# A change to a kernel

A Trainium2 kernel in raw Bass. Each change is traced through the code before it is run; then its result is given, and at the end why.

## The inputs

From the reference program:

~~~python
D_MODEL = 1024
BATCH = 1
SEQ = 512
DEPTH = 1
CTX_LEN = 256
GRID_W = 64
N_SUBLAYERS = 3
D_FF = 2816
FFN_HALF = 0.5
GLA_HEADS = 4
GLA_DK = 64
GLA_DV = 128
GLA_GATE_RANK = 16
GLA_GATE_NORMALIZER = 16.0
HGRN_HEADS = 4
HGRN_DK = 128
HGRN_DV = 128
GLA_QK = GLA_HEADS * GLA_DK
GLA_V = GLA_HEADS * GLA_DV
HGRN_K = HGRN_HEADS * HGRN_DK
HGRN_V = HGRN_HEADS * HGRN_DV
MIX_WIDTH = GLA_V + HGRN_V
IN_SPLITS = (GLA_QK, GLA_QK, GLA_V, GLA_V, GLA_GATE_RANK, GLA_GATE_RANK, HGRN_K, HGRN_K, HGRN_K, HGRN_V, HGRN_V)
IN_WIDTH = sum(IN_SPLITS)
CHUNK = 32
LN_EPS = 1e-5
NORM_EPS = 1e-6
POS_THETA = 10000.0
DN_ALPHA = (2.0 * DEPTH) ** 0.25
DN_BETA = (8.0 * DEPTH) ** -0.25
kernel_name = "hybrid_gla_hgrn2_dit_layer"
_drawn_inputs = setup_inputs
def setup_inputs(seed: int = 0) -> dict:
    key = jax.random.key(seed)
    ks = jax.random.split(key, 24)
    f32 = jnp.float32
    def w(k, shape, fan_in, scale=1.0):
        return jax.random.normal(k, shape, f32) * (scale * fan_in ** -0.5)
    def noise(k, shape, scale):
        return jax.random.normal(k, shape, f32) * scale
    n_mod = 3 * N_SUBLAYERS
    return {
        "x": jax.random.normal(ks[0], (BATCH, SEQ, D_MODEL), f32),
        "c": jax.random.normal(ks[1], (BATCH, D_MODEL), f32),
        "ctx": jax.random.normal(ks[2], (BATCH, CTX_LEN, D_MODEL), f32),
        "c_ctx": jax.random.normal(ks[3], (D_MODEL,), f32),
        "w_ada": w(ks[4], (DEPTH, D_MODEL, n_mod * D_MODEL), D_MODEL, 0.5),
        "b_ada": noise(ks[5], (DEPTH, n_mod * D_MODEL), 0.02),
        "ln_gain": 1.0 + noise(ks[6], (DEPTH, N_SUBLAYERS, D_MODEL), 0.05),
        "ln_bias": noise(ks[7], (DEPTH, N_SUBLAYERS, D_MODEL), 0.02),
        "ffn1_w_in": w(ks[8], (DEPTH, D_MODEL, 2 * D_FF), D_MODEL),
        "ffn1_w_out": w(ks[9], (DEPTH, D_FF, D_MODEL), D_FF, DN_BETA),
        "w_mix_in": w(ks[10], (DEPTH, D_MODEL, IN_WIDTH), D_MODEL),
        "gla_a2_fwd": w(ks[11], (DEPTH, GLA_GATE_RANK, GLA_QK), GLA_GATE_RANK),
        "gla_a2_bwd": w(ks[12], (DEPTH, GLA_GATE_RANK, GLA_QK), GLA_GATE_RANK),
        "gla_a_bias_fwd": noise(ks[13], (DEPTH, GLA_QK), 0.1),
        "gla_a_bias_bwd": noise(ks[14], (DEPTH, GLA_QK), 0.1),
        "hgrn_lb_logits": noise(ks[15], (2, DEPTH + 1, HGRN_K), 0.1),
        "gla_norm_gain": 1.0 + noise(ks[16], (DEPTH, GLA_DV), 0.05),
        "hgrn_norm_gain": 1.0 + noise(ks[17], (DEPTH, HGRN_DV), 0.05),
        "w_mix_out": w(ks[18], (DEPTH, MIX_WIDTH, D_MODEL), MIX_WIDTH, DN_BETA),
        "ffn2_w_in": w(ks[19], (DEPTH, D_MODEL, 2 * D_FF), D_MODEL),
        "ffn2_w_out": w(ks[20], (DEPTH, D_FF, D_MODEL), D_FF, DN_BETA),
    }
def setup_inputs(seed=0):
    import zlib
    import numpy as np
    out = dict(_drawn_inputs(seed))
    spreads = {}
    factors = {'ctx': 7.275,
     'c_ctx': 8.0,
     'b_ada': 5.222,
     'gla_a2_fwd': 3.587,
     'gla_a_bias_fwd': 8.0,
     'gla_a_bias_bwd': 8.0,
     'hgrn_lb_logits': 8.0,
     'gla_norm_gain': 8.0,
     'hgrn_norm_gain': 8.0}
    for name, (base, spread) in spreads.items():
        noise = np.random.default_rng([zlib.crc32(name.encode()), seed]).standard_normal(out[name].shape)
        drawn = base * np.exp(spread * noise) if base else spread * noise
        out[name] = jnp.asarray(drawn.astype(out[name].dtype))
    for name, factor in factors.items():
        out[name] = (out[name] * factor).astype(out[name].dtype)
    return out
~~~

## The kernel

This version passes the check below. Parts that the changes do not touch are left out, as marked.

~~~python
from contextlib import ExitStack
import concourse.bass as bass
from concourse import mybir
F32 = mybir.dt.float32
F32R = mybir.dt.float32r
I32 = mybir.dt.int32
ALU = mybir.AluOpType
ACT = mybir.ActivationFunctionType
P = 128
D = 1024
KT = D // P
FF = 2816
CTX, SEQ = 256, 512
TOK = CTX + SEQ
TC, TL = CTX // P, SEQ // P
TT = TC + TL
# ... lines 17 to 21 left out
ALPHA = 2.0 ** 0.25
# ... lines 23 to 26 left out
N_ROWS = 110
SLOT = 8 * 256
# ... lines 29 to 35 stand in the diff
    def __init__(self, sem, names_gla, names_hgrn):
        self.sem, self.names = sem, {"G": list(names_gla), "H": list(names_hgrn)}
        self.turn = 0
# ... lines 39 to 47 left out
        self.kind, self.turn = group[0], 0
# ... lines 49 to 67 left out
        for i, _, _ in heads_of(kind):
# ... lines 69 to 97 left out
        for i, _, _ in heads_of(kind):
# ... lines 99 to 101 left out
def build(nc, t, out):
    with ExitStack() as ctx:
        def sb(name, shape, dt=F32, where=ctx):
            return where.enter_context(nc.sbuf_tensor(name, shape, dt))
        def sem(name):
            return ctx.enter_context(nc.semaphore(name))
        h_hi = sb("h_hi", [P, KT, TOK], F32R)
        h_lo = sb("h_lo", [P, KT, TOK], F32R)
        xtok = sb("xtok", [P, TT, D])
# ... lines 111 to 114 left out
        gain_b, bias_b, xn = (work[:, i * D:(i + 1) * D] for i in range(3))
        hfull = work[:, 3 * D:4 * D].rearrange("p (k c) -> p k c", c=P)
        ident = sb("ident", [P, P])
# ... lines 118 to 121 left out
        scale1 = sb("scale1", [P, KT, 2])
        gate_w = sb("gate_w", [P, KT, 2])
        lb = sb("lb", [P, 2, HGRN_HEADS])
        lb1 = sb("lb1", [P, 2, HGRN_HEADS])
# ... lines 126 to 132 stand in the diff
        cmask = sb("cmask", [P, CPT])
        smask = sb("smask", [P, TOK], mybir.dt.bfloat16)
        amask = sb("amask", [P, 2, P], I32)
        attT = sb("attT", [P, 2, P])
        def ffn_set(where, tag, n_hidden, n):
# ... lines 138 to 149 stand in the diff
            qdec = [sb(f"qdec{d}", [P, SEQ], F32, s2) for d in range(2)]
            kinv = [sb(f"kinv{d}", [P, SEQ], F32, s2) for d in range(2)]
            tail = [sb(f"tail{d}", [P, TOK], F32, s2) for d in range(2)]
            vtok = [sb(f"vtok{i}", [P, TT, P], F32, s2) for i in range(2)]
# ... lines 154 to 158 left out
        with ExitStack() as s3:
            ffn2 = ffn_set(s3, "ffn2", max(FFN2_PARTS), n2)
        T = [work[:, i * TOK:(i + 1) * TOK] for i in range(5)]
        ctx_part = xtok[:, 0:TC, :].rearrange("p a b -> p (a b)")
# ... lines 163 to 165 left out
        yT1 = ffn1[2][:, :, :].rearrange("p k c -> p (k c)")
        prow = [yT1[:, i * 512:(i + 1) * 512] for i in range(TL)]
        pcol = yT1[:, TL * 512:(TL + 1) * 512]
# ... lines 169 to 175 stand in the diff
        s_loaded = [sem(f"slot{s}_loaded") for s in range(2)]
# ... lines 177 to 182 stand in the diff
        s_cols_ps = sem("cols_turned")
        s_cols = sem("cols_ready")
        s_silu_c = sem("silu_c_ready")
        s_lbe = sem("lb_exp_ready")
# ... lines 187 to 194 stand in the diff
        s_hhi = sem("h_hi_ready")
# ... lines 196 to 198 left out
        s_r = sem("residual_summed")
# ... lines 200 to 218 left out
        ffn_phases = {}
        pair, n_in, n_out = 0, 0, 0
        for name, parts in (("A", FFN1_PARTS), ("B", FFN1_PARTS), ("mix", None), ("F", FFN2_PARTS)):
            if parts is None:
# ... lines 223 to 225 left out
                continue
            first, ph = 0, []
            for n in parts:
                ph.append((n, first, pair, pair + n // 2, n_in, n_out))
                pair += n // 2 + 4
                n_in += n // 2
                n_out += 4
# ... lines 233 to 238 stand in the diff
            ph = ffn_phases[name]
            for j, (_, _, p_in, p_out, _, _) in enumerate(ph):
                y0_after[p_in] = y0_after[p_out] = n0
                y1_before[p_in] = y1_before[p_out] = n_1
                y0_wait[p_out] = [max(n0 - 2 + 2 * u, 0) if j == 0 else n0 for u in range(2)]
                y1_wait[p_out] = [max(n_1 - 2 + 2 * u, 0) if j else n_1 for u in range(2)]
                y0_wait[p_out][0] = max(n0 - 2, 0)
                y1_wait[p_out][0] = max(n_1 - 2, 0)
                if j == 0:
                    n0 += KT
# ... lines 249 to 251 left out
        pre_jobs = ([(tt, 0) for tt in range(TT)] + [(tt, 1) for tt in range(TT)]
                    + [(tt, 2) for tt in range(TC, TT)])
        post_jobs = [(tt, 0) for tt in range(TT)] + [(tt, s) for s in (1, 2) for tt in range(TC, TT)]
        w1i = t["ffn1_w_in"].rearrange("(k p) n -> p k n", p=P)
        w1o = t["ffn1_w_out"].rearrange("(k p) n -> p k n", p=P)
        w2i = t["ffn2_w_in"].rearrange("(k p) n -> p k n", p=P)
        w2o = t["ffn2_w_out"].rearrange("(k p) n -> p k n", p=P)
        wmi = t["w_mix_in"].rearrange("(k p) n -> p k n", p=P)
        wmo = t["w_mix_out"].rearrange("(k p) n -> p k n", p=P)
        wad = t["w_ada"].rearrange("(k p) n -> p k n", p=P)
# ... lines 262 to 268 left out
        @block.sync
# ... lines 270 to 280 stand in the diff
                            slot_free(s, p)
                            c0 = (first - 2 * p_in) * P + s * FF
# ... lines 283 to 290 stand in the diff
                            k0 = first + s * (n // 2)
                            for a, b in halves(n // 2):
# ... lines 293 to 300 stand in the diff
            sp.dma_start(rows[R_BADA:R_BADA + 72, :], t["b_ada"]).then_inc(s_const, 16)
            sp.dma_start(rows[R_GBIAS:R_GBIAS + 2, :], t["gla_a_bias_fwd"]).then_inc(s_const, 16)
            sp.dma_start(rows[R_GBIAS + 2:R_GBIAS + 4, :], t["gla_a_bias_bwd"]).then_inc(s_const, 16)
            sp.dma_start(rows[R_LB:R_LB + 16, :], t["hgrn_lb_logits"]).then_inc(s_const, 16)
            sp.dma_start(rows[R_GAIN:R_GAIN + 1, :], t["gla_norm_gain"]).then_inc(s_const, 16)
            sp.dma_start(rows[R_GAIN + 1:R_GAIN + 2, :], t["hgrn_norm_gain"]).then_inc(s_const, 16)
            sp.dma_start(rows[R_C:R_C + 8, :], t["c"]).then_inc(s_const, 16)
            sp.dma_start(rows[R_C + 8:R_C + 16, :], t["c_ctx"]).then_inc(s_const, 16)
            sp.dma_start(ident[:, :], t["k_ident"]).then_inc(s_const, 16)
            sp.dma_start(ones[:, :], t["k_ones"]).then_inc(s_const, 16)
# ... lines 311 to 317 stand in the diff
                sp.dma_start(xtok[:, TC + i, :], t["x"][i * P:(i + 1) * P, :]).then_inc(s_x, 16)
                for r in range(2):
# ... lines 320 to 330 stand in the diff
                    for i, c0 in enumerate(pieces):
                        sp.dma_start(slot_view(w_raw[s], 2 * KT, P)[:, i * KT:(i + 1) * KT, :],
                                     wmi[:, :, bass.ds(c0, P)]).then_inc(s_loaded[s], 16)
                    return
                (c0, width), = pieces
                for a, b in halves(KT):
                    sp.dma_start(slot_view(w_raw[s], KT, width)[:, a:b, :],
                                 wmi[:, a:b, bass.ds(c0, width)]).then_inc(s_loaded[s], 16)
# ... lines 339 to 354 left out
            for i in range(2):
                p = mix_out_pair + i
                for s in range(2):
                    slot_free(s, p)
                    for a, b in halves(KT):
                        sp.dma_start(slot_view(w_raw[s], KT, 256)[:, a:b, :],
# ... lines 361 to 367 stand in the diff
                sp.wait_ge(s_xnew, TT + TL + i + 1)
                sp.dma_start(out[i * P:(i + 1) * P, :], xtok[:, TC + i, :]).then_inc(s_out, 16)
            sp.wait_ge(s_out, 16 * TL)
        @block.gpsimd
        def _(pool):
# ... lines 373 to 378 stand in the diff
            pool.dma_start(a2[0][0:16, :], t["gla_a2_fwd"]).then_inc(s_a2, 16)
            pool.dma_start(a2[1][16:32, :], t["gla_a2_bwd"]).then_inc(s_a2, 16)
        @block.scalar
        def _(act):
            def split_hi(s, p):
                act.wait_ge(s_loaded[s], p * 32 + 32)
                act.wait_ge(s_lo[s], p + SEED)
# ... lines 386 to 401 stand in the diff
                act.wait_ge(s_hhi, q)
                for k in range(KT):
                    ins = nc.scalar.activation(hfull[:, k, :], turn[:, k * P:(k + 1) * P], ACT.Identity,
                                               bias=mods[:, (3 * s + 1) * KT + k, v:v + 1],
                                               scale=scale1[:, k, v:v + 1])
# ... lines 407 to 416 stand in the diff
                        act.wait_ge(s_done[0], p + 1)
                        split_hi(0, p + 1)
                        act.wait_ge(s_hf, i * 2 + 2 * i0 + SEED)
                        for u in range(2):
                            nc.scalar.activation(sg[:, u, :], psA[:, u, 0:n], ACT.Silu).then_inc(s_silu, 1)
                        act.wait_ge(s_done[1], p + 1)
                        split_hi(1, p + 1)
                        for u in range(2):
                            act.wait_ge(s_hf, i * 2 + (2 * i0 + u + 1) + SEED)
                            nc.scalar.activation(hid_hi[:, bass.ds(i * 2 + u, 1), :], hf[:, u:u + 1, :],
                                                 ACT.Copy).then_inc(s_hidhi, 1)
                    def out_pair(p, u, d):
                        act.wait_ge(s_done[0], p + 1)
                        split_hi(0, p + 1)
                        act.wait_ge(s_done[1], p + 1)
                        if j == 0:
                            for v in range(2):
                                nc.scalar.activation(yT[:, bass.ds(d + v, 1), :], psA[:, 2 * u + v:2 * u + v + 1, 0:n],
                                                     ACT.Copy).then_inc(s_y0, 1)
                    last = p_out + 3 == last_pair
                    if not last:
                        with act.Fori(0, 2) as hh:
                            for u in range(2):
                                p = hh * 2 + (p_out + u)
                                out_pair(p, u, hh * 4 + 2 * u)
                                split_hi(1, p + 1)
                    else:
                        for o in range(3):
                            out_pair(p_out + o, o % 2, 2 * o)
                            split_hi(1, p_out + o + 1)
                act.wait_ge(s_scale, gate_count)
                act.wait_ge(s_y1, y1_after[phases[0][2]] + SEED)
                for k in range(KT):
                    for v, a, b in segs:
                        ins = nc.scalar.activation(yT[:, k, a:b], yT[:, k, a:b], ACT.Copy,
                                                   scale=gate_w[:, k, v:v + 1])
                ins.then_inc(s_ygate, 1)
# ... lines 454 to 456 left out
            nc.scalar.activation(small[:, 0:16], cols[:, R_C:R_C + 16], ACT.Silu).then_inc(s_silu_c, 1)
# ... lines 458 to 473 stand in the diff
                p = mix_group_pair(g)
# ... lines 475 to 481 left out
                def gating(d, s):
                    lat = slice(TC * P, TOK)
# ... lines 484 to 493 left out
                if kind == "G":
# ... lines 495 to 505 left out
                    for d in range(2):
# ... lines 507 to 509 left out
                        acs.done(nc.scalar.activation(dst.rearrange("p (a b) -> p a b", b=n1),
                                                      psX[:, 2 * d:2 * d + 2, 0:n1], ACT.Identity,
                                                      bias=cols[:, b0:b0 + 1]), f"z{d}")
# ... lines 513 to 559 left out
                for i, _, _ in heads_of(kind):
                    wait_pe(f"o{TL - 1}{i}")
# ... lines 562 to 567 left out
                    acs.done(nc.scalar.activation(T[2][:, 0:SEQ], psA[:, i, :], ACT.Ln, bias=eps_rms[:, :],
                                                  scale=1.0 / P), f"lnms{i}")
# ... lines 570 to 577 left out
            for k in range(KT):
                nc.scalar.activation(h_hi[:, k, TC * P:TOK], mT[:, k, :], ACT.Copy).then_inc(s_mhi, 1)
            act.wait_ge(s_m, KT)
            act.wait_ge(s_scale, 4)
            for i in range(2):
                p = mix_out_pair + i
                for s in range(2):
                    act.wait_ge(s_done[s], p + 1)
                    split_hi(s, p + 1)
                    for u in range(2):
# ... lines 588 to 599 stand in the diff
            def link(ins):
                own[0] += 1
                ins.then_inc(s_own, 1)
                dve.wait_ge(s_own, own[0])
# ... lines 604 to 607 left out
            def ada_out(b):
                dve.wait_ge(s_ada_done, b + 1)
                bias = cols[:, bass.ds(b * 2, 2)].unsqueeze(2).to_broadcast([P, 2, 2])
                nc.vector.tensor_tensor(mods[:, bass.ds(b * 2, 2), :], ada_ps, bias, ALU.add).then_inc(s_ada_out, 1)
            n_stat = [0]
            def normalize(src, dst, done):
                for i in range(2):
                    ins = nc.vector.bn_stats(stats[:, 6 * i:6 * i + 6], src[:, i * 512:(i + 1) * 512])
# ... lines 616 to 629 stand in the diff
            def post(q):
# ... lines 631 to 637 stand in the diff
                dve.wait_ge(s_gb, 32 * (s + 1))
# ... lines 639 to 644 stand in the diff
                nc.vector.tensor_scalar(scale1[:, :, :], mods[:, 24 * s:24 * s + 8, :], 1.0, None,
                                        ALU.add).then_inc(s_scale, 1)
            def gate_of(s):
# ... lines 648 to 655 stand in the diff
                        split_lo(0, p + 1)
                        dve.wait_ge(s_done[1], p + 1)
                        dve.wait_ge(s_hid, i * 2 + 2 * i0 + SEED)
                        for u in range(2):
                            dve.wait_ge(s_silu, i * 2 + (2 * i0 + u + 1) + SEED)
                            nc.vector.tensor_tensor(hf[:, u, :], psA[:, 2 + u, 0:n], sg[:, u, :],
                                                    ALU.mult).then_inc(s_hf, 1)
                        split_lo(1, p + 1)
                        for u in range(2):
                            dve.wait_ge(s_hidhi, i * 2 + (2 * i0 + u + 1))
# ... lines 666 to 673 stand in the diff
                        if j:
                            for v in range(2):
                                y = yT[:, bass.ds(d + v, 1), :]
                                nc.vector.tensor_tensor(y, psA[:, 2 * u + v:2 * u + v + 1, 0:n], y,
                                                        ALU.add).then_inc(s_y1, 1)
                    if j:
                        dve.wait_ge(s_y0, y0_after[p_out] + SEED)
                        dve.wait_ge(s_y1, y1_before[p_out] + SEED)
                    if p_out + 3 == last_pair:
                        for o in range(3):
                            out_pair(p_out + o, o % 2, 2 * o)
                            split_lo(1, p_out + o + 1)
                        dve.wait_ge(s_done[1], p_out + 4)
                        for v in range(2):
                            y = yT[:, 6 + v:7 + v, :]
                            nc.vector.tensor_tensor(y, psA[:, 2 + v:3 + v, 0:n], y, ALU.add).then_inc(s_y1, 1)
                    else:
                        with dve.Fori(0, 2) as hh:
                            for u in range(2):
# ... lines 693 to 700 stand in the diff
            nc.vector.tensor_copy(cols[:, :], psX[:, 3, 0:N_ROWS]).then_inc(s_cols, 1)
# ... lines 702 to 704 left out
            link(nc.vector.tensor_tensor(lb[:, :, :], lg[:, :, 0, :], lg[:, :, 1, :], ALU.max))
            for l in range(2):
                ins = nc.vector.tensor_tensor(ex[:, :, l, :], lg[:, :, l, :], lb[:, :, :], ALU.subtract)
            link(ins)
            dve.wait_ge(s_lbe, 1)
            link(nc.vector.tensor_tensor(lb1[:, :, :], ex[:, :, 0, :], ex[:, :, 1, :], ALU.add))
            link(nc.vector.reciprocal(lb1[:, :, :], lb1[:, :, :]))
            link(nc.vector.tensor_tensor(lb[:, :, :], ex[:, :, 0, :], lb1[:, :, :], ALU.mult))
            link(nc.vector.tensor_scalar(lb1[:, :, :], lb[:, :, :], -1.0, 1.0, ALU.mult, ALU.add))
            dve.wait_ge(s_x, 16 * (TT + 2 * TL + 1))
            for i in range(TL):
                x = xtok[:, TC + i, :]
                nc.vector.tensor_tensor(x[:, 0:512], x[:, 0:512], prow[i], ALU.add)
                ins = nc.vector.tensor_tensor(x[:, 512:D], x[:, 512:D], pcol, ALU.add)
            link(ins)
# ... lines 720 to 738 stand in the diff
                p = mix_group_pair(g)
# ... lines 740 to 806 left out
                for s in range(TT):
# ... lines 808 to 815 left out
                    for c in range(CPT):
                        j = s * CPT + c
                        for d in range(2):
# ... lines 819 to 829 left out
                            else:
                                wait_self(f"S{d}_{j - 1}")
                                ins = nc.vector.scalar_tensor_tensor(
# ... lines 833 to 835 left out
                for tt in range(TL):
                    for i, _, _ in heads_of(kind):
                        for d in range(2):
                            wait_pe(f"att{tt}{i}{d}")
# ... lines 840 to 866 left out
            with dve.Fori(0, HGRN_HEADS) as h:
                mixer(("H", h))
            for k in range(KT):
                dve.wait_ge(s_mhi, k + 1)
                nc.vector.tensor_tensor(h_lo[:, k, TC * P:TOK], mT[:, k, :],
                                        h_hi[:, k, TC * P:TOK].bitcast(F32), ALU.subtract).then_inc(s_m, 1)
            gate_of(1)
            scale_of(2)
# ... lines 875 to 887 stand in the diff
                nc.tensor.matmul(dst, w_l, x_h, start=start, stop=False)
                nc.tensor.matmul(dst, w_h, x_l, start=False, stop=False)
                return nc.tensor.matmul(dst, w_h, x_h, start=False, stop=stop)
            def project(s, view, c, width, cells):
                for dst, a, n in cells:
                    for k in range(KT):
                        ins = product(dst, view(w_hi[s])[:, k, c:c + width], view(w_lo[s])[:, k, c:c + width],
# ... lines 895 to 922 stand in the diff
                        pe.wait_ge(s_y0, y0_after[p_in] + SEED)
                        pe.wait_ge(s_y1, y1_before[p_in] + SEED)
                    with pe.Fori(0, tiles // 2) as i:
                        p = i + p_in
                        for s, free in ((0, s_silu), (1, s_hf)):
                            pe.wait_ge(s_lo[s], p + 1 + SEED)
                            pe.wait_ge(free, i * 2 + 2 * i0 + SEED)
# ... lines 930 to 937 stand in the diff
                        for s in range(2):
                            pe.wait_ge(s_lo[s], p + 1 + SEED)
                            for v in range(2):
                                for k in range(kk):
                                    hk = s * kk + k
                                    c = slice(v * P, (v + 1) * P)
                                    ins = product(psA[:, 2 * u + v, 0:n], slot_view(w_hi[s], kk, 256)[:, k, c],
                                                  slot_view(w_lo[s], kk, 256)[:, k, c], hid_hi[:, hk, :],
                                                  hid_lo[:, hk, :], hk == 0, hk == tiles - 1)
                            ins.then_inc(s_done[s], 1)
                    with pe.Fori(0, 2) as hh:
                        for u in range(2):
                            p = hh * 2 + (p_out + u)
                            if j == 0:
                                pe.wait_ge(s_y0, hh * 4 + y0_wait[p_out][u] + SEED)
# ... lines 953 to 975 stand in the diff
                p = mix_group_pair(g)
# ... lines 977 to 981 left out
                def all_tokens(bank):
                    return [(psA[:, bank, 0:n1], 0, n1), (psA[:, bank + 1, 0:n1], n1, n1)]
# ... lines 984 to 990 left out
                if kind == "H":
# ... lines 992 to 998 left out
                    project(1, second, 0, P, [(psX[:, 3, :], TC * P, SEQ)]).then_inc(s_done[1], 1)
# ... lines 1000 to 1037 left out
                def turn_tail(m):
# ... lines 1039 to 1043 left out
                    tt = scan_tiles(d)[s]
# ... lines 1045 to 1047 left out
                for m in range(2 * TT):
# ... lines 1049 to 1051 left out
                    tt = scan_tiles(d)[s]
                    wait_dve(f"kt{m}")
                    if s:
                        wait_dve(f"S{d}_{s * CPT - 1}")
# ... lines 1056 to 1062 left out
                for d in range(2):
                    wait_dve(f"S{d}_{NCH - 2}")
                seq = [(a, i) for a in range(TL) for i, _, _ in heads]
                for at, (tt, i) in enumerate(seq):
                    _, p0, pn = heads[i]
# ... lines 1068 to 1074 left out
                    for d in range(2):
                        wait_dve(f"am{tt}{i}{d}")
# ... lines 1077 to 1093 left out
            pe.wait_ge(s_h, 2 * TT)
# ... lines 1095 to 1098 left out
            pe.wait_ge(s_m, KT)
            pe.wait_ge(acs.sem, acs.before(("H", HGRN_HEADS)))
            for i in range(2):
                for s in range(2):
# ... lines 1103 to 1105 left out
                    for u in range(2):
                        ins = project(s, lambda w: slot_view(w, KT, 256), u * P, P,
# ... lines 1108 to 1121 stand in the diff
    omega = np.float32(1.0) / np.power(np.float32(10000.0), np.arange(quarter, dtype=np.float32) / np.float32(quarter))
    def emb(n):
# ... lines 1124 to 1161 left out
~~~

## The check

Each version is built for the chip and then run in the instruction-level simulator with its race detector on. The run must end, and the outputs must be finite and agree with the reference within bounds. A version can fail by a data race, a semaphore race, a deadlock, NaN or inf, wrong values, a read of memory that it has not written, or a refusal by the build. The simulator fills memory that was never written with NaN and refuses most reads of bytes that still belong to an earlier tile. The race detector takes semaphore waits and drains, with what follows from them, as order. Queue order serves between TensorE's matmuls and transposes, except in the row-tile case below; on another engine it does not order a compute instruction's write after an earlier compute instruction's read, whatever the distance. It also counts as data races, when nothing orders them, two engines on one PSUM bank and 32-partition quadrant, reads included; two matmuls from different row tiles of one tiling mode into one bank and quadrant; and two Pool instructions in which different Q7 cores both read or both write the same 16 partitions, the cores being counted from each operand's start partition. A wait on an engine's compute instruction covers its earlier compute instructions. Most reads of SBUF or PSUM bytes last written under another tensor's name are refused, padding included.

## Change 1, to the kernel above

~~~diff
--- before.py
+++ after.py
@@ -29,7 +29,7 @@
 FFN1_GROUPS = ((0, 3), (3, 3))
 FFN1_PARTS = (12, 10)
 FFN2_PARTS = (8, 8, 6)
-ADA_FIRST = 11
+ADA_FIRST = 8
 ADA_BLOCKS = 36
 SEED = 1
 class Steps:
@@ -126,7 +126,7 @@
         small = sb("small", [P, 32])
         stats = sb("stats", [P, 12])
         mv = sb("mv", [P, 2])
-        lnv = sb("lnv", [P, 1])
+        std = sb("std", [P, 1])
         rstd = sb("rstd", [P, 1])
         eps_ln = sb("eps_ln", [P, 1])
         eps_rms = sb("eps_rms", [P, 1])
@@ -138,12 +138,13 @@
             return (sb(f"hid_hi_{tag}", [P, n_hidden, n], F32R, where),
                     sb(f"hid_lo_{tag}", [P, n_hidden, n], F32R, where),
                     sb(f"yT_{tag}", [P, KT, n], F32, where),
-                    sb(f"silu_{tag}", [P, 2, n], F32, where),
-                    sb(f"hidden_{tag}", [P, 2, n], F32, where))
+                    sb(f"glu_{tag}", [P, 4, n], F32, where))
         n1, n2 = FFN1_GROUPS[0][1] * P, SEQ
         with ExitStack() as s1:
             ffn1 = ffn_set(s1, "ffn1", max(FFN1_PARTS), n1)
-            w_ada = sb("ada_block", [P, KT, 256], F32, s1)
+            ada_slots = [sb("ada_block", [P, KT, 256], F32, s1)]
+        with ExitStack() as s0:
+            ada_slots += [sb(f"ada_block{i}", [P, KT, 256], F32, s0) for i in range(1, 4)]
         with ExitStack() as s2:
             mT = sb("mT", [P, KT, SEQ], F32, s2)
             St = [sb(f"state{d}", [P, LC, P], F32, s2) for d in range(2)]
@@ -169,7 +170,13 @@
         psA = ctx.enter_context(nc.psum_tensor("psA", [P, 4, 512], F32))
         psX = ctx.enter_context(nc.psum_tensor("psX", [P, 4, 512], F32))
         turn = psX[:, 0:2, :].rearrange("p a b -> p (a b)")
+        turn_y = psX[:, 2:4, :].rearrange("p a b -> p (a b)")
         ada_ps = psX[:, 2, 0:4].rearrange("p (a b) -> p a b", b=2)
+        def ada_slot(b):
+            return ada_slots[0 if b is None else b % 4]
+        def xn_of(q):
+            glu = ffn1[3] if q < 2 * TT else ffn2[3]
+            return xn if q % 2 == 0 else glu[:, :, :].rearrange("p a b -> p (a b)")[:, 0:D]
         s_zero = sem("constants_set")
         s_const = sem("constants_loaded")
         s_x = sem("x_loaded")
@@ -177,6 +184,7 @@
         s_hi = [sem(f"slot{s}_hi_ready") for s in range(2)]
         s_lo = [sem(f"slot{s}_lo_ready") for s in range(2)]
         s_done = [sem(f"slot{s}_products_done") for s in range(2)]
+        s_ada_first = [sem(f"ada_slot{i}_loaded") for i in range(4)]
         s_ada_loaded = sem("ada_loaded")
         s_ada_done = sem("ada_products_done")
         s_ada_out = sem("ada_evacuated")
@@ -187,8 +195,7 @@
         s_own = sem("vector_chain")
         s_scale = sem("scale_ready")
         s_stat = sem("stats_ready")
-        s_rstd = sem("rstd_ready")
-        s_lnv = sem("ln_var_ready")
+        s_std = sem("std_ready")
         s_xn = sem("xn_ready")
         s_turned = sem("x_turned")
         s_mod = sem("modulated")
@@ -233,6 +240,17 @@
                 first += n
             ffn_phases[name] = ph
         last_pair = pair - 1
+        ada_plan, ada_after, block_at = {}, [], ADA_FIRST
+        for name in "AB":
+            for n, _, p_in, p_out, _, _ in ffn_phases[name]:
+                for start, count in ((p_in, n // 2), (p_out, 4)):
+                    if block_at + count > ADA_BLOCKS:
+                        continue
+                    extra = (ADA_BLOCKS - ADA_FIRST) - 25 > len(ada_plan)
+                    ada_plan[start] = (block_at - start, block_at + count if extra else None)
+                    block_at += count + extra
+            ada_after.append(block_at)
+        assert block_at == ADA_BLOCKS
         y0_before, y1_before, y0_after, y1_after, y0_wait, y1_wait = {}, {}, {}, {}, {}, {}
         n0 = n_1 = 0
         for name in ("A", "B", "F"):
@@ -270,11 +288,7 @@
         def _(sp):
             def slot_free(s, p):
                 sp.wait_ge(s_lo[s], p + SEED)
-            def ada(b):
-                if not (isinstance(b, int) and b == 0):
-                    sp.wait_ge(s_ada_done, b)
-                sp.dma_start(w_ada[:, :, :], wad[:, :, bass.ds(b * 256, 256)]).then_inc(s_ada_loaded, 16)
-            def ffn_loads(phases, wi, wo, with_ada):
+            def ffn_loads(phases, wi, wo):
                 for n, first, p_in, p_out, _, _ in phases:
                     with sp.Fori(p_in, p_in + n // 2) as p:
                         for s in range(2):
@@ -283,8 +297,6 @@
                             for a, b in halves(KT):
                                 sp.dma_start(slot_view(w_raw[s], KT, 256)[:, a:b, :],
                                              wi[:, a:b, bass.ds(p * 256 + c0, 256)]).then_inc(s_loaded[s], 16)
-                        if with_ada(p_in):
-                            ada(p + ADA_FIRST)
                     with sp.Fori(p_out, p_out + 4) as p:
                         for s in range(2):
                             slot_free(s, p)
@@ -293,8 +305,6 @@
                                 sp.dma_start(slot_view(w_raw[s], n // 2, 256)[:, a:b, :],
                                              wo[:, k0 + a:k0 + b, bass.ds(p * 256 - p_out * 256, 256)]
                                              ).then_inc(s_loaded[s], 16)
-                        if with_ada(p_out):
-                            ada(p + ADA_FIRST)
             def gain_bias(s):
                 for dst, name in ((gain_b, "ln_gain"), (bias_b, "ln_bias")):
                     sp.dma_start(dst, t[name][s:s + 1, :].broadcast_to([P, D])).then_inc(s_gb, 16)
@@ -311,7 +321,6 @@
             sp.dma_start(cmask[:, :], t["k_cmask"]).then_inc(s_const, 16)
             sp.dma_start(smask[:, :], t["k_smask"]).then_inc(s_const, 16)
             sp.dma_start(amask[:, :, :], t["k_amask"]).then_inc(s_const, 16)
-            ada(0)
             for tt in range(TC):
                 sp.dma_start(xtok[:, tt, :], t["ctx"][tt * P:(tt + 1) * P, :]).then_inc(s_x, 16)
             for i in range(TL):
@@ -320,11 +329,9 @@
                     sp.dma_start(prow[i][r * 64:(r + 1) * 64, :],
                                  t["k_prow"][2 * i + r:2 * i + r + 1, :].broadcast_to([64, 512])).then_inc(s_x, 16)
             sp.dma_start(pcol, t["k_pcol"]).then_inc(s_x, 16)
-            for b in range(1, ADA_FIRST):
-                ada(b)
             gain_bias(0)
-            ffn_loads(ffn_phases["A"], w1i, w1o, lambda p: True)
-            ffn_loads(ffn_phases["B"], w1i, w1o, lambda p: p + ADA_FIRST < ADA_BLOCKS)
+            ffn_loads(ffn_phases["A"], w1i, w1o)
+            ffn_loads(ffn_phases["B"], w1i, w1o)
             def mix_slot(s, p, *pieces):
                 slot_free(s, p)
                 if len(pieces) == 2:
@@ -361,7 +368,7 @@
                                      wmo[:, a:b, (2 * i + s) * 256:(2 * i + s + 1) * 256]).then_inc(s_loaded[s], 16)
             sp.wait_ge(dvs.sem, dvs.before(("H", HGRN_HEADS)))
             gain_bias(1)
-            ffn_loads(ffn_phases["F"], w2i, w2o, lambda p: False)
+            ffn_loads(ffn_phases["F"], w2i, w2o)
             sp.wait_ge(s_xnew, TT + TL)
             gain_bias(2)
             for i in range(TL):
@@ -373,6 +380,25 @@
             nc.gpsimd.memset(attT[:, :, :], 0.0).then_inc(s_zero, 1)
             nc.gpsimd.memset(eps_ln[:, :], 1e-5).then_inc(s_zero, 1)
             nc.gpsimd.memset(eps_rms[:, :], 1e-6).then_inc(s_zero, 1)
+            def ada(b):
+                if not isinstance(b, int):
+                    pool.wait_ge(s_ada_done, b)
+                elif b >= 4:
+                    pool.wait_ge(s_ada_done, b if b >= ADA_FIRST else b - 3)
+                first = isinstance(b, int) and b < ADA_FIRST
+                pool.dma_start(ada_slot(b if first else None)[:, :, :], wad[:, :, bass.ds(b * 256, 256)]
+                               ).then_inc(s_ada_first[b % 4] if first else s_ada_loaded, 16)
+            for b in range(ADA_FIRST):
+                ada(b)
+            for name in "AB":
+                for n, _, p_in, p_out, _, _ in ffn_phases[name]:
+                    for start, count in ((p_in, n // 2), (p_out, 4)):
+                        if start in ada_plan:
+                            off, extra = ada_plan[start]
+                            with pool.Fori(start + off, start + off + count) as b:
+                                ada(b)
+                            if extra is not None:
+                                ada(extra)
             pool.wait_ge(s_xn, 2 * TT)
             nc.gpsimd.memset(ctx_part[0:32, TOK:TOK + 512], 0.0).then_inc(s_a2z, 1)
             pool.wait_ge(s_a2z, 1)
@@ -386,16 +412,13 @@
                 act.wait_ge(s_done[s], p)
                 nc.scalar.activation(w_hi[s][:, :], w_raw[s][:, :], ACT.Copy).then_inc(s_hi[s], 1)
             n_stat = [0]
-            def rstd_of():
+            def std_of():
                 n_stat[0] += 1
                 act.wait_ge(s_stat, n_stat[0])
-                nc.scalar.activation(lnv[:, :], mv[:, 1:2], ACT.Ln, bias=eps_ln[:, :]).then_inc(s_lnv, 1)
-                act.wait_ge(s_lnv, n_stat[0])
-                nc.scalar.activation(rstd[:, :], lnv[:, :], ACT.Exp, scale=-0.5).then_inc(s_rstd, 1)
-            def pre(q):
+                nc.scalar.activation(std[:, :], mv[:, 1:2], ACT.Sqrt, bias=eps_ln[:, :]).then_inc(s_std, 1)
+            def modulate(q):
                 tt, s = pre_jobs[q]
                 v = 1 if tt < TC else 0
-                rstd_of()
                 act.wait_ge(s_scale, (1, 3, 5)[s])
                 act.wait_ge(s_turned, q + 1)
                 act.wait_ge(s_h, q)
@@ -407,10 +430,21 @@
                 ins.then_inc(s_mod, 1)
                 act.wait_ge(s_mod, q + 1)
                 nc.scalar.activation(h_hi[:, :, tt * P:(tt + 1) * P], hfull, ACT.Copy).then_inc(s_hhi, 1)
-            def post(q):
-                rstd_of()
+            def norms(posts, pres):
+                for i in range(max(len(posts), len(pres))):
+                    if posts:
+                        std_of()
+                    if posts and pres and i:
+                        modulate(pres[i - 1])
+                    if pres:
+                        std_of()
+                    if not posts and i:
+                        modulate(pres[i - 1])
+                if pres:
+                    modulate(pres[-1])
             def ffn(phases, bufs, n, gate_count, gated, segs):
-                hid_hi, _, yT, sg, hf = bufs
+                hid_hi, _, yT, glu = bufs
+                sg, hf = glu[:, 0:2, :], glu[:, 2:4, :]
                 for j, (tiles, _, p_in, p_out, i0, _) in enumerate(phases):
                     with act.Fori(0, tiles // 2) as i:
                         p = i + p_in
@@ -458,16 +492,13 @@
             act.wait_ge(s_own, 2)
             nc.scalar.activation(small[:, 16:32], small[:, 16:32], ACT.Exp).then_inc(s_lbe, 1)
             act.wait_ge(s_zero, 3)
-            for q in range(TT):
-                pre(q)
             for s in range(2):
                 split_hi(s, 0)
+            norms([], range(TT))
             for g, (t0, nt) in enumerate(FFN1_GROUPS):
                 segs = [(1, 0, TC * P), (0, TC * P, n1)] if g == 0 else [(0, 0, n1)]
                 ffn(ffn_phases["AB"[g]], ffn1, n1, 2, g + 1, segs)
-                for q in range(t0, t0 + nt):
-                    post(q)
-                    pre(TT + q)
+                norms(range(t0, t0 + nt), range(TT + t0, TT + t0 + nt))
             def mixer(g):
                 kind, _ = g
                 acs.start(g)
@@ -588,12 +619,9 @@
                         d = 4 * i + 2 * s + u
                         nc.scalar.activation(mT[:, d, :], psA[:, 2 * s + u, :], ACT.Copy,
                                              scale=gate_w[:, d, 0:1]).then_inc(s_mo, 1)
-            for q in range(TT, TT + TL):
-                post(q)
-                pre(2 * TT + q - TT)
+            norms(range(TT, TT + TL), range(2 * TT, 2 * TT + TL))
             ffn(ffn_phases["F"], ffn2, n2, 6, 3, [(0, 0, n2)])
-            for q in range(TT + TL, TT + 2 * TL):
-                post(q)
+            norms(range(TT + TL, TT + 2 * TL), [])
         @block.vector
         def _(dve):
             own = [0]
@@ -616,14 +644,17 @@
                 link(ins)
                 n_stat[0] += 1
                 nc.vector.bn_aggr(mv[:, :], stats[:, :]).then_inc(s_stat, 1)
-                dve.wait_ge(s_rstd, n_stat[0])
                 dve.wait_ge(s_stat, n_stat[0])
+                dve.wait_ge(s_std, n_stat[0])
+                link(nc.vector.reciprocal(rstd[:, :], std[:, :]))
                 done(nc.vector.tensor_scalar(dst, src, mv[:, 0:1], rstd[:, 0:1], ALU.subtract, ALU.mult))
             def pre(q):
                 tt, s = pre_jobs[q]
-                if q:
-                    dve.wait_ge(s_turned, q)
-                normalize(xtok[:, tt, :], xn, lambda ins: ins.then_inc(s_xn, 1))
+                if q > 1:
+                    dve.wait_ge(s_turned, q - 1)
+                normalize(xtok[:, tt, :], xn_of(q), lambda ins: ins.then_inc(s_xn, 1))
+            def low_part(q):
+                tt, s = pre_jobs[q]
                 dve.wait_ge(s_hhi, q + 1)
                 nc.vector.tensor_tensor(h_lo[:, :, tt * P:(tt + 1) * P], hfull,
                                         h_hi[:, :, tt * P:(tt + 1) * P].bitcast(F32), ALU.subtract).then_inc(s_h, 1)
@@ -631,7 +662,7 @@
                 tt, s = post_jobs[q]
                 x = xtok[:, tt, :]
                 dve.wait_ge(s_yturned, q + 1)
-                ins = nc.vector.scalar_tensor_tensor(out=x, in0=x, scalar=ALPHA, in1=turn, op0=ALU.mult, op1=ALU.add)
+                ins = nc.vector.scalar_tensor_tensor(out=x, in0=x, scalar=ALPHA, in1=turn_y, op0=ALU.mult, op1=ALU.add)
                 ins.then_inc(s_r, 1)
                 dve.wait_ge(s_r, q + 1)
                 normalize(x, x, link)
@@ -639,6 +670,18 @@
                 link(nc.vector.tensor_tensor(x, x, gain_b, ALU.mult))
                 nc.vector.tensor_tensor(x, x, bias_b, ALU.add).then_inc(s_xnew, 1)
                 dve.wait_ge(s_xnew, q + 1)
+            def norms(posts, pres):
+                for i in range(max(len(posts), len(pres))):
+                    if posts:
+                        post(posts[i])
+                    if posts and pres and i:
+                        low_part(pres[i - 1])
+                    if pres:
+                        pre(pres[i])
+                    if not posts and i:
+                        low_part(pres[i - 1])
+                if pres:
+                    low_part(pres[-1])
             def scale_of(s):
                 dve.wait_ge(s_ada_out, min(12 * s + 8, ADA_BLOCKS))
                 dve.wait_ge(s_mod, (0, TT, 2 * TT)[s])
@@ -648,8 +691,9 @@
                 dve.wait_ge(s_ada_out, 12 * s + 12)
                 nc.vector.tensor_scalar(gate_w[:, :, :], mods[:, 24 * s + 16:24 * s + 24, :],
                                         1.0 if s == 1 else 0.5, None, ALU.mult).then_inc(s_scale, 1)
-            def ffn(phases, bufs, n, with_ada):
-                hid_hi, hid_lo, yT, sg, hf = bufs
+            def ffn(phases, bufs, n):
+                hid_hi, hid_lo, yT, glu = bufs
+                sg, hf = glu[:, 0:2, :], glu[:, 2:4, :]
                 for j, (tiles, _, p_in, p_out, i0, _) in enumerate(phases):
                     with dve.Fori(0, tiles // 2) as i:
                         p = i + p_in
@@ -666,8 +710,10 @@
                             nc.vector.tensor_tensor(hid_lo[:, bass.ds(i * 2 + u, 1), :], hf[:, u:u + 1, :],
                                                     hid_hi[:, bass.ds(i * 2 + u, 1), :].bitcast(F32),
                                                     ALU.subtract).then_inc(s_hid, 1)
-                        if with_ada(p_in):
-                            ada_out(p + ADA_FIRST)
+                        if p_in in ada_plan:
+                            ada_out(p + ada_plan[p_in][0])
+                    if p_in in ada_plan and ada_plan[p_in][1] is not None:
+                        ada_out(ada_plan[p_in][1])
                     def out_pair(p, u, d):
                         split_lo(0, p + 1)
                         dve.wait_ge(s_done[1], p + 1)
@@ -693,8 +739,10 @@
                                 p = hh * 2 + (p_out + u)
                                 out_pair(p, u, hh * 4 + 2 * u)
                                 split_lo(1, p + 1)
-                                if with_ada(p_out):
-                                    ada_out(p + ADA_FIRST)
+                                if p_out in ada_plan:
+                                    ada_out(p + ada_plan[p_out][0])
+                    if p_out in ada_plan and ada_plan[p_out][1] is not None:
+                        ada_out(ada_plan[p_out][1])
             for ring in (s_lo[0], s_lo[1], s_hf, s_hid, s_y1):
                 dve.sem_inc(ring, SEED)
             dve.wait_ge(s_cols_ps, 1)
@@ -720,19 +768,15 @@
             for b in range(ADA_FIRST):
                 ada_out(b)
             scale_of(0)
-            for q in range(TT):
-                pre(q)
             for s in range(2):
                 split_lo(s, 0)
+            norms([], range(TT))
             for g, (t0, nt) in enumerate(FFN1_GROUPS):
-                ffn(ffn_phases["AB"[g]], ffn1, n1,
-                    (lambda p: True) if g == 0 else (lambda p: p + ADA_FIRST < ADA_BLOCKS))
+                ffn(ffn_phases["AB"[g]], ffn1, n1)
                 if g == 0:
                     gate_of(0)
                     scale_of(1)
-                for q in range(t0, t0 + nt):
-                    post(q)
-                    pre(TT + q)
+                norms(range(t0, t0 + nt), range(TT + t0, TT + t0 + nt))
             def mixer(g):
                 kind, n = g
                 dvs.start(g)
@@ -875,13 +919,10 @@
             for i in range(2):
                 for s in range(2):
                     split_lo(s, mix_out_pair + i + 1)
-            for q in range(TT, TT + TL):
-                post(q)
-                pre(TT + q)
-            ffn(ffn_phases["F"], ffn2, n2, lambda p: False)
+            norms(range(TT, TT + TL), range(2 * TT, 2 * TT + TL))
+            ffn(ffn_phases["F"], ffn2, n2)
             gate_of(2)
-            for q in range(TT + TL, TT + 2 * TL):
-                post(q)
+            norms(range(TT + TL, TT + 2 * TL), [])
         @block.tensor
         def _(pe):
             def product(dst, w_h, w_l, x_h, x_l, start, stop):
@@ -895,28 +936,39 @@
                                       h_hi[:, k, a:a + n], h_lo[:, k, a:a + n], k == 0, k == KT - 1)
                 return ins
             def ada(b):
-                pe.wait_ge(s_ada_loaded, b * 16 + 16)
+                first = isinstance(b, int) and b < ADA_FIRST
+                w_a = ada_slot(b if first else None)
+                if first:
+                    pe.wait_ge(s_ada_first[b % 4], 16 * (b // 4 + 1))
+                else:
+                    pe.wait_ge(s_ada_loaded, b * 16 - 16 * (ADA_FIRST - 1))
                 pe.wait_ge(s_ada_out, b)
                 for j in range(2):
                     for k in range(KT):
-                        ins = nc.tensor.matmul(ada_ps[:, j, :], w_ada[:, k, j * P:(j + 1) * P],
+                        ins = nc.tensor.matmul(ada_ps[:, j, :], w_a[:, k, j * P:(j + 1) * P],
                                                small[:, k:16:KT], start=k == 0, stop=k == KT - 1)
                 ins.then_inc(s_ada_done, 1)
             def pre(q):
                 pe.wait_ge(s_xn, q + 1)
                 pe.wait_ge(s_mod, q)
-                pe.wait_ge(s_r, 0 if q < TT else q - TT + 1)
                 for k in range(KT):
-                    ins = nc.tensor.transpose(turn[:, k * P:(k + 1) * P], xn[:, k * P:(k + 1) * P], ident[:, :])
+                    ins = nc.tensor.transpose(turn[:, k * P:(k + 1) * P], xn_of(q)[:, k * P:(k + 1) * P], ident[:, :])
                 ins.then_inc(s_turned, 1)
             def post(q, yT, c0):
-                pe.wait_ge(s_mod, q + TT if q < TT + TL else 2 * TT + TL)
                 pe.wait_ge(s_r, q)
                 for k in range(KT):
-                    ins = nc.tensor.transpose(turn[:, k * P:(k + 1) * P], yT[:, k, c0:c0 + P], ident[:, :])
+                    ins = nc.tensor.transpose(turn_y[:, k * P:(k + 1) * P], yT[:, k, c0:c0 + P], ident[:, :])
                 ins.then_inc(s_yturned, 1)
-            def ffn(phases, bufs, n, c0, with_ada):
-                hid_hi, hid_lo, yT, _, _ = bufs
+            def norms(posts, pres, yT=None):
+                for i in range(len(posts) or len(pres)):
+                    if posts and i == 0:
+                        post(posts[0], yT, 0)
+                    if i + 1 < len(posts):
+                        post(posts[i + 1], yT, (i + 1) * P)
+                    if pres:
+                        pre(pres[i])
+            def ffn(phases, bufs, n, c0):
+                hid_hi, hid_lo, yT, _ = bufs
                 view = lambda w: slot_view(w, KT, 256)
                 for j, (tiles, _, p_in, p_out, i0, _) in enumerate(phases):
                     if j:
@@ -930,8 +982,10 @@
                             for u in range(2):
                                 ins = project(s, view, u * P, P, [(psA[:, 2 * s + u, 0:n], c0, n)])
                             ins.then_inc(s_done[s], 1)
-                        if with_ada(p_in):
-                            ada(p + ADA_FIRST)
+                        if p_in in ada_plan:
+                            ada(p + ada_plan[p_in][0])
+                    if p_in in ada_plan and ada_plan[p_in][1] is not None:
+                        ada(ada_plan[p_in][1])
                     pe.wait_ge(s_hid, 2 * i0 + tiles + SEED)
                     def out_pair(p, u):
                         kk = tiles // 2
@@ -953,23 +1007,22 @@
                             else:
                                 pe.wait_ge(s_y1, hh * 4 + y1_wait[p_out][u] + SEED)
                             out_pair(p, u)
-                            if with_ada(p_out):
-                                ada(p + ADA_FIRST)
+                            if p_out in ada_plan:
+                                ada(p + ada_plan[p_out][0])
+                    if p_out in ada_plan and ada_plan[p_out][1] is not None:
+                        ada(ada_plan[p_out][1])
             pe.wait_ge(s_const, 16 * 13)
             nc.tensor.transpose(psX[:, 3, 0:N_ROWS], rows[0:N_ROWS, :], ident[0:N_ROWS, 0:N_ROWS]).then_inc(s_cols_ps, 1)
             pe.wait_ge(s_silu_c, 1)
             for b in range(ADA_FIRST):
                 ada(b)
-            for q in range(TT):
-                pre(q)
+            norms([], range(TT))
             pe.wait_ge(s_h, TT)
             for g, (t0, nt) in enumerate(FFN1_GROUPS):
-                ffn(ffn_phases["AB"[g]], ffn1, n1, t0 * P,
-                    (lambda p: True) if g == 0 else (lambda p: p + ADA_FIRST < ADA_BLOCKS))
+                ffn(ffn_phases["AB"[g]], ffn1, n1, t0 * P)
                 pe.wait_ge(s_ygate, g + 1)
-                for q in range(t0, t0 + nt):
-                    post(q, ffn1[2], (q - t0) * P)
-                    pre(TT + q)
+                pe.wait_ge(s_ada_out, ada_after[g])
+                norms(range(t0, t0 + nt), range(TT + t0, TT + t0 + nt), ffn1[2])
             def mixer(g):
                 kind, n = g
                 pes.start(g)
@@ -1108,14 +1161,11 @@
                                       [(psA[:, 2 * s + u, :], TC * P, SEQ)])
                     ins.then_inc(s_done[s], 1)
             pe.wait_ge(s_mo, KT)
-            for q in range(TT, TT + TL):
-                post(q, mT, (q - TT) * P)
-                pre(TT + q)
+            norms(range(TT, TT + TL), range(2 * TT, 2 * TT + TL), mT)
             pe.wait_ge(s_h, len(pre_jobs))
-            ffn(ffn_phases["F"], ffn2, n2, TC * P, lambda p: False)
+            ffn(ffn_phases["F"], ffn2, n2, TC * P)
             pe.wait_ge(s_ygate, 3)
-            for q in range(TT + TL, TT + 2 * TL):
-                post(q, ffn2[2], (q - TT - TL) * P)
+            norms(range(TT + TL, TT + 2 * TL), [], ffn2[2])
 def position_rows():
     import numpy as np
     quarter = D // 4
~~~

### Trace

1. Hunks in order.
   - ADA_FIRST goes from 11 to 8, and `lnv` is renamed `std`.
   - `silu_` and `hidden_` merge into `glu` [P,4,n].
   - Three more ada slots come from a new stack `s0`, opened after `s1` has closed.
   - `turn_y` is psX banks 2-3, and `xn_of` alternates xn with glu.
   - `s_ada_first[4]` is new; `s_std` replaces `s_rstd` and `s_lnv`; `ada_plan` and `ada_after` are new.
   - SP loses the ada loads and Pool gains them.
   - ACT gets `std_of`, `modulate` and `norms`, with split_hi(s,0) moved earlier.
   - DVE gets a reciprocal, `low_part` and `norms`, with split_lo moved earlier.
   - PE gets new ada waits, `turn_y` in post, fewer waits in pre and post, and an added `s_ada_out` wait.

2. Plan arithmetic.
   - A has phases (p_in 0, 6 trips), (p_out 6, 4), (10, 5), (15, 4). B starts at 19 with 6.
   - `extra = (ADA_BLOCKS - ADA_FIRST) - 25 > len(ada_plan)` means 3 > len, so it is true for the first three.
   - block_at runs 8→15→20→26→30, and A appends 30. B's first goes 30→36, and the rest exceed 36 and are skipped. `ada_after` = [30, 36], and the assertion holds.
   - The offsets are 8, 9, 10, 11, 11. DVE's gate_of(0) needs 12 blocks and scale_of(1) needs 20, both within 30. Later waits for 24, 32 and 36 are met.

3. Does each load reach the slot that PE reads?
   - Block 5 goes to slot 1 after `s_ada_done` >= 2, so block 1 has been consumed. PE waits for s_ada_first[1] >= 32.
   - Block 7 waits for 4, with its slot last used by block 3.
   - Block 8 comes from the Pool loop as a register. It goes to slot 0 after done >= 8. PE waits for s_ada_loaded >= 8*16-112 = 16.
   - Block 14 is an int: Pool waits for 14 and PE for 112, which is seven loads. Block 35 gives 448, which is 28 loads.
   - No two loads on one of these semaphores are in flight together, since each waits for the consumer of the one before. The partial increments that the Trainium skill's DMA page warns of under a shared semaphore therefore cannot mislead a wait.

4. Aliasing of `s0` and `s1`.
   - `s0` reuses bytes from the base of `s1`: 3 × 8 KiB = 24 KiB. hid_hi is 12*384*4 = 18 KiB and hid_lo the same, so yT starts at 36 KiB, glu at 48 KiB and slot 0 at 54 KiB.
   - Can hid_hi be written while block 7 is still read? ACT's first hid_hi write follows `act.wait_ge(s_done[0], p + 1)`, from a PE product issued after all eight ada blocks, and DVE's hid_lo write also waits for `s_done`.
   - prow and pcol sit in yT, beyond 24 KiB. hid reads follow hid writes, so no stale name is read.

5. glu as an xn buffer.
   - It holds 4*384 = 1536 floats, enough for 1024.
   - Jobs 1, 3 and 5 write it before ffn A. ACT's sg write waits for s_done[0], which follows PE's transposes.
   - Job 7 writes it after ffn A. DVE has waited for `s_yturned`, PE before that for `s_ygate`, and that covers ACT's reads of hf.
   - Jobs 13 and 15 use ffn2's glu at 48-56 KiB. mT, still read by PE, is 0-16 KiB. The mixer's tensors above have had their last use, by PE's `s_m` and `s_mo` waits, before the post whose `s_yturned` DVE waits for. Lines 154-158 are left out, so their exact extents are unseen.
   - Job 11's glu1 overlaps mixer tensors. DVE's low_part(11) waits for s_hhi 12, after s_turned 12, so the read is over.

6. Two-deep xn. `if q > 1: dve.wait_ge(s_turned, q - 1)`: q=2 waits for 1 (job 0 turned), q=7 for 6 (job 5), q=15 for 14 (job 13). Parity gives the same buffer at q-2.

7. normalize state.
   - Could reciprocal n+1 overwrite rstd under tensor_scalar n? The link on bn_stats n+1 waits for an instruction later than tensor_scalar n, which covers it. The same link guards mv.
   - std: ACT's write n+1 waits for s_stat n+1, incremented after reciprocal n was linked.
   - ACT's read of mv is over once DVE passes `s_std`.
   - Math: 1/sqrt(var+1e-5), equal to the old form. eps_ln is set before `act.wait_ge(s_zero, 3)`, which precedes norms.

8. First norms, in order.
   - DVE: pre0, pre1, low0, pre2, low1.
   - ACT: std0, std1, mod0, std2, mod1.
   - PE pre1 waits for s_mod 1 from mod0, which needs s_scale 1 (from `scale_of(0)`, before DVE's norms), s_turned 1 and std1's stat. DVE pre2 needs s_turned 1. mod1 needs s_h 1 from low0, already issued. This advances, and the last low5 follows mod5.

9. Mixed norms.
   - PE: post0, post1, pre6, post2, pre7, pre8.
   - DVE: post0, pre6, post1, low6, pre7, post2, low7, pre8, low8.
   - ACT: std, std, std, mod6, std, std, mod7, std, mod8.
   - post1 on PE needs s_r 1, given in DVE's post0. DVE post1 needs s_yturned 2. low6 needs mod6, which needs PE pre6, which needs s_xn 7. post2 needs s_r 2. There is no cycle.
   - Statistic order matches on both engines: post, pre, post, pre.

10. PSUM. ACT reads banks 0-1 and PE rewrites them after `s_mod` >= q. DVE reads banks 2-3 and PE rewrites them after `s_r` >= q.
    - Does bank 2 collide with ada_ps? Before the first turn_y write of each FFN1 group PE waits for `s_ada_out` 30 or 36.
    - In reverse, ada block 30 in ffn B writes bank 2, and DVE's post2 read precedes its s_xn 9, which PE's pre(8) waited for. That closes it without an explicit s_r 3.
    - After B, s_xn 12 covers post5, and s_h 12 covers ACT's last turn read before the mixer. After the mixer, `s_m` and `s_mo` cover DVE and ACT. The final post(10) waits for s_r 10.

11. h_hi and h_lo rewrites for the next sublayer follow s_turned, later than that group's PE products. scale1's rewrite waits for `s_mod`.

12. Moved splits. ACT waits for s_loaded 32; SP reaches those loads with no wait but s_lo >= SEED, raised at DVE's start. DVE's split_lo needs s_hi, issued before ACT's norms. No circle forms. Removing SP's ada_done waits only lets w_raw and gain loads start early, and nothing printed touches those bytes before; the w_raw declaration is left out.

13. Pool tail. `s_xn` >= 12 comes after all 36 loads. Block 35 needs done 35, from ffn B, so Pool finishes in time and DVE and PE wait for nothing from Pool before that. Descriptors are [128,8,256] runs of 1 KiB with no cast, legal from Pool.

14. Operands. scalar_tensor_tensor has one PSUM input, reciprocal is SBUF [P,1], and transposes are fp32 SBUF to PSUM. All are legal.

15. Weighing. No fault survives. The riskiest new access is turn_y in bank 2 beside ada_ps, closed by `pe.wait_ge(s_ada_out, ada_after[g])` and, in reverse, by pre(8)'s `pe.wait_ge(s_xn, q + 1)`. Next is glu_ffn2 over mixer tensors, closed through `s_yturned`. The forecast is that it should pass; what remains of risk lies in the lines left out.

Verdict before the run: it passes the check (chance of passing: 85 in 100).

### Result

The version passed the check.

## Why change 1 passed

A near version failed with a semaphore race:

~~~text
SemaphoreRace: PE (I-4499) waits for semaphore $111 ada_loaded >= 16, which can be met by Pool (I-657) (incremented it to 16) and also by Pool (I-660) (incremented it to 64): on hardware the wait may pass after either.
~~~

From that version to this one:

~~~diff
--- before.py
+++ after.py
@@ -185,4 +185,5 @@
         s_lo = [sem(f"slot{s}_lo_ready") for s in range(2)]
         s_done = [sem(f"slot{s}_products_done") for s in range(2)]
+        s_ada_first = [sem(f"ada_slot{i}_loaded") for i in range(4)]
         s_ada_loaded = sem("ada_loaded")
         s_ada_done = sem("ada_products_done")
@@ -240,5 +241,5 @@
             ffn_phases[name] = ph
         last_pair = pair - 1
-        ada_plan, block_at = {}, ADA_FIRST
+        ada_plan, ada_after, block_at = {}, [], ADA_FIRST
         for name in "AB":
             for n, _, p_in, p_out, _, _ in ffn_phases[name]:
@@ -249,4 +250,5 @@
                     ada_plan[start] = (block_at - start, block_at + count if extra else None)
                     block_at += count + extra
+            ada_after.append(block_at)
         assert block_at == ADA_BLOCKS
         y0_before, y1_before, y0_after, y1_after, y0_wait, y1_wait = {}, {}, {}, {}, {}, {}
@@ -384,6 +386,7 @@
                 elif b >= 4:
                     pool.wait_ge(s_ada_done, b if b >= ADA_FIRST else b - 3)
-                pool.dma_start(ada_slot(b if isinstance(b, int) and b < ADA_FIRST else None)[:, :, :],
-                               wad[:, :, bass.ds(b * 256, 256)]).then_inc(s_ada_loaded, 16)
+                first = isinstance(b, int) and b < ADA_FIRST
+                pool.dma_start(ada_slot(b if first else None)[:, :, :], wad[:, :, bass.ds(b * 256, 256)]
+                               ).then_inc(s_ada_first[b % 4] if first else s_ada_loaded, 16)
             for b in range(ADA_FIRST):
                 ada(b)
@@ -934,6 +937,10 @@
                 return ins
             def ada(b):
-                w_a = ada_slot(b if isinstance(b, int) and b < ADA_FIRST else None)
-                pe.wait_ge(s_ada_loaded, b * 16 + 16)
+                first = isinstance(b, int) and b < ADA_FIRST
+                w_a = ada_slot(b if first else None)
+                if first:
+                    pe.wait_ge(s_ada_first[b % 4], 16 * (b // 4 + 1))
+                else:
+                    pe.wait_ge(s_ada_loaded, b * 16 - 16 * (ADA_FIRST - 1))
                 pe.wait_ge(s_ada_out, b)
                 for j in range(2):
@@ -1015,5 +1022,5 @@
                 ffn(ffn_phases["AB"[g]], ffn1, n1, t0 * P)
                 pe.wait_ge(s_ygate, g + 1)
-                pe.wait_ge(s_ada_out, 12 * (g + 1) + 8 if g == 0 else ADA_BLOCKS)
+                pe.wait_ge(s_ada_out, ada_after[g])
                 norms(range(t0, t0 + nt), range(TT + t0, TT + t0 + nt), ffn1[2])
             def mixer(g):
~~~

The easiest place to break was the start of the ada loads on Pool. Blocks 0 to 3 go to four slots with no wait between them, so four DMAs may be in flight.

In the near version all of them incremented `s_ada_loaded`, and PE waited with `b * 16 + 16`. For b = 0 that is 16. The message says that I-657, which brings the count to 16, and I-660, which brings it to 64 (four loads of 16), can each meet that wait. PE could therefore multiply with slot 0 before its load had landed.

This version gives each slot its own semaphore through `s_ada_first[b % 4] if first else s_ada_loaded`, and PE waits for `16 * (b // 4 + 1)`. Block b + 4 is issued only after `s_ada_done` >= b + 1, so two loads never share one of these semaphores in flight. From block 8 on there is one slot, and `pool.wait_ge(s_ada_done, b)` serialises the loads; the wait value is `b * 16 - 16 * (ADA_FIRST - 1)`, 16 for block 8.

The deciding rule is the one behind the message: a load's increment that a wait does not count must be ordered after the wait or after the loads' increments that it counts. One semaphore per in-flight slot, as the Trainium skill's DMA page advises, meets it.

The other difference, `ada_after[g]` in place of 20 for the first group, is not what the message names. There `s_ygate`, reached through `gate_of(0)`, already follows the evacuation of block 29.

On a chip. No chip run of this version is shown, and a pass in the simulator leaves that open.

The trace in hindsight. The forecast was right. Step 3 decided it: it took the loads slot by slot and closed the shared-semaphore risk that the near version's run shows.

Step 13 is false where it says "DVE and PE wait for nothing from Pool before that". PE waits for 8 loads on `s_ada_first` and 28 on `s_ada_loaded`, all issued by Pool before its `s_xn` wait. What holds is that none of these needs Pool's later work.

Step 5 partly rested on left-out lines 154-158, and step 12 on the left-out `w_raw` declaration. The pass settles in the simulator the doubts over glu beside mixer tensors and over bank 2 shared by `turn_y` and `ada_ps`.

To carry over. When a single DMA buffer becomes several slots loaded ahead, check that each load which a wait does not count is ordered after that wait or after the loads that it counts, or has a semaphore of its own, and recount the wait values where the scheme returns to one slot.
